# A change to a kernel

A Trainium2 kernel in Tile for eight cores. Each change is traced through the code before it is run; then its result is given, and at the end why.

## The reference

~~~python
import jax, jax.numpy as jnp
from jax import lax
import numpy as np
D_MODEL = 1024
BATCH = 1
SEQ = 256
DEPTH = 2
CHUNK = 64
N_MIXERS = 2
LRU_WIDTH = D_MODEL
LRU_BLOCKS = 8
LRU_BLOCK = LRU_WIDTH // LRU_BLOCKS
CONV_WIDTH = 4
LRU_C = 8.0
FOX_HEADS = 16
FOX_HEAD_DIM = D_MODEL // FOX_HEADS
Q_BLOCK = 2 * CHUNK
D_FF = 7 * D_MODEL // 2
N_EXPERTS = 8
TOP_K = 2
RMS_EPS = 1e-6
N_LRU = (DEPTH + 1) // 2
N_FOX = DEPTH // 2
N_DENSE = (DEPTH + 1) // 2
N_MOE = DEPTH // 2
kernel_name = "hybrid_rglru_fox_moe_trunk"
def rms_norm(x, g):
    xf = x.astype(jnp.float32)
    y = xf * lax.rsqrt(jnp.mean(xf * xf, axis=-1, keepdims=True) + RMS_EPS)
    return (y * g.astype(jnp.float32)).astype(x.dtype)
def _lin_combine(c1, c2):
    a1, b1 = c1
    a2, b2 = c2
    return a1 * a2, a2 * b1 + b2
def rg_lru_mixer(h, w_in, conv_w, conv_b, w_a, b_a, w_x, b_x, log_lambda, w_out):
    B, S, _ = h.shape
    proj = h @ w_in
    y_branch, x_branch = jnp.split(proj, 2, axis=-1)
    y_branch = jax.nn.gelu(y_branch)
    xc = lax.conv_general_dilated(
        x_branch, conv_w[:, None, :].astype(x_branch.dtype), window_strides=(1,),
        padding=[(CONV_WIDTH - 1, 0)], dimension_numbers=('NWC', 'WIO', 'NWC'),
        feature_group_count=LRU_WIDTH) + conv_b
    xb = xc.reshape(B, S, LRU_BLOCKS, LRU_BLOCK)
    r = jax.nn.sigmoid(jnp.einsum('bshi,hij->bshj', xb, w_a).reshape(B, S, LRU_WIDTH) + b_a)
    gi = jax.nn.sigmoid(jnp.einsum('bshi,hij->bshj', xb, w_x).reshape(B, S, LRU_WIDTH) + b_x)
    log_a = -LRU_C * r.astype(jnp.float32) * jax.nn.softplus(-log_lambda.astype(jnp.float32))
    a = jnp.exp(log_a)
    mult = jnp.sqrt(-jnp.expm1(2.0 * log_a))
    b = mult * (gi * xc).astype(jnp.float32)
    _, hseq = lax.associative_scan(_lin_combine, (a, b), axis=1)
    return (hseq.astype(h.dtype) * y_branch) @ w_out
def fox_mixer(h, w_in, b_f, q_gain, k_gain, w_out):
    B, S, D = h.shape
    proj = h @ w_in
    q, k, v, g, f = jnp.split(proj, [D, 2 * D, 3 * D, 4 * D], axis=-1)
    q = rms_norm(q.reshape(B, S, FOX_HEADS, FOX_HEAD_DIM), q_gain)
    k = rms_norm(k.reshape(B, S, FOX_HEADS, FOX_HEAD_DIM), k_gain)
    v = v.reshape(B, S, FOX_HEADS, FOX_HEAD_DIM)
    log_f = jax.nn.log_sigmoid(f.astype(jnp.float32) + b_f.astype(jnp.float32))
    F = jnp.cumsum(log_f, axis=1).transpose(0, 2, 1)
    qh = q.transpose(0, 2, 1, 3)
    kh = k.transpose(0, 2, 1, 3)
    vh = v.transpose(0, 2, 1, 3)
    nb = S // Q_BLOCK
    q_blocks = qh.reshape(B, FOX_HEADS, nb, Q_BLOCK, FOX_HEAD_DIM).transpose(2, 0, 1, 3, 4)
    F_blocks = F.reshape(B, FOX_HEADS, nb, Q_BLOCK).transpose(2, 0, 1, 3)
    key_pos = jnp.arange(S)
    scale = FOX_HEAD_DIM ** -0.5
    def attend(args):
        qb, Fq, blk = args
        s = jnp.einsum('bhqd,bhkd->bhqk', qb, kh, preferred_element_type=jnp.float32) * scale
        s = s + Fq[..., None] - F[:, :, None, :]
        q_pos = blk * Q_BLOCK + jnp.arange(Q_BLOCK)
        s = jnp.where(key_pos[None, :] <= q_pos[:, None], s, -jnp.inf)
        p = jax.nn.softmax(s, axis=-1)
        return jnp.einsum('bhqk,bhkd->bhqd', p.astype(vh.dtype), vh)
    o = lax.map(attend, (q_blocks, F_blocks, jnp.arange(nb)))
    o = o.transpose(1, 0, 3, 2, 4).reshape(B, S, D)
    o = o * jax.nn.sigmoid(g)
    return o @ w_out
def swiglu(h, w_gate, w_up, w_down):
    return (jax.nn.silu(h @ w_gate) * (h @ w_up)) @ w_down
def moe_swiglu(h, router, w_gate, w_up, w_down):
    B, S, D = h.shape
    t = h.reshape(B * S, D)
    logits = (t @ router).astype(jnp.float32)
    top_v, top_i = lax.top_k(logits, TOP_K)
    w = jax.nn.softmax(top_v, axis=-1)
    combine = jnp.sum(jax.nn.one_hot(top_i, N_EXPERTS, dtype=jnp.float32) * w[..., None], axis=1)
    out = jnp.zeros_like(t)
    for e in range(N_EXPERTS):
        out = out + combine[:, e:e + 1].astype(t.dtype) * swiglu(t, w_gate[e], w_up[e], w_down[e])
    return out.reshape(B, S, D)
def setup_float32(seed: int = 0) -> dict:
    key = jax.random.key(0)
    ks = jax.random.split(key, 24)
    f32 = jnp.float32
    nrm = lambda k, shape, s: jax.random.normal(k, shape, f32) * s
    D = D_MODEL
    u = jax.random.uniform(ks[8], (N_LRU, LRU_WIDTH), f32, minval=0.9, maxval=0.999)
    a0 = u ** (1.0 / LRU_C)
    log_lambda = jnp.log(a0) - jnp.log1p(-a0)
    return {
        "x": nrm(ks[0], (BATCH, SEQ, D), 1.0),
        "norm_mix": 1.0 + nrm(ks[1], (DEPTH, D), 0.01),
        "norm_ffn": 1.0 + nrm(ks[2], (DEPTH, D), 0.01),
        "lru_w_in": nrm(ks[3], (N_LRU, D, 2 * LRU_WIDTH), D ** -0.5),
        "lru_conv_w": nrm(ks[4], (N_LRU, CONV_WIDTH, LRU_WIDTH), CONV_WIDTH ** -0.5),
        "lru_conv_b": nrm(ks[5], (N_LRU, LRU_WIDTH), 0.01),
        "lru_w_a": nrm(ks[6], (N_LRU, LRU_BLOCKS, LRU_BLOCK, LRU_BLOCK), LRU_BLOCK ** -0.5),
        "lru_b_a": nrm(ks[7], (N_LRU, LRU_WIDTH), 0.01),
        "lru_w_x": nrm(ks[9], (N_LRU, LRU_BLOCKS, LRU_BLOCK, LRU_BLOCK), LRU_BLOCK ** -0.5),
        "lru_b_x": nrm(ks[10], (N_LRU, LRU_WIDTH), 0.01),
        "lru_log_lambda": log_lambda,
        "lru_w_out": nrm(ks[11], (N_LRU, LRU_WIDTH, D), LRU_WIDTH ** -0.5),
        "fox_w_in": nrm(ks[12], (N_FOX, D, 4 * D + FOX_HEADS), D ** -0.5),
        "fox_b_f": jax.random.uniform(ks[13], (N_FOX, FOX_HEADS), f32, minval=1.0, maxval=6.0),
        "fox_q_gain": 1.0 + nrm(ks[14], (N_FOX, FOX_HEAD_DIM), 0.01),
        "fox_k_gain": 1.0 + nrm(ks[15], (N_FOX, FOX_HEAD_DIM), 0.01),
        "fox_w_out": nrm(ks[16], (N_FOX, D, D), D ** -0.5),
        "ffn_w_gate": nrm(ks[17], (N_DENSE, D, D_FF), D ** -0.5),
        "ffn_w_up": nrm(ks[18], (N_DENSE, D, D_FF), D ** -0.5),
        "ffn_w_down": nrm(ks[19], (N_DENSE, D_FF, D), D_FF ** -0.5),
        "moe_router": nrm(ks[20], (N_MOE, D, N_EXPERTS), D ** -0.5),
        "moe_w_gate": nrm(ks[21], (N_MOE, N_EXPERTS, D, D_FF), D ** -0.5),
        "moe_w_up": nrm(ks[22], (N_MOE, N_EXPERTS, D, D_FF), D ** -0.5),
        "moe_w_down": nrm(ks[23], (N_MOE, N_EXPERTS, D_FF, D), D_FF ** -0.5),
    }
def reference_float32(x, norm_mix, norm_ffn, lru_w_in, lru_conv_w, lru_conv_b, lru_w_a, lru_b_a,
              lru_w_x, lru_b_x, lru_log_lambda, lru_w_out, fox_w_in, fox_b_f, fox_q_gain,
              fox_k_gain, fox_w_out, ffn_w_gate, ffn_w_up, ffn_w_down, moe_router,
              moe_w_gate, moe_w_up, moe_w_down):
    for i in range(DEPTH):
        j = i // 2
        hn = rms_norm(x, norm_mix[i])
        if i % N_MIXERS == 0:
            x = x + rg_lru_mixer(hn, lru_w_in[j], lru_conv_w[j], lru_conv_b[j], lru_w_a[j],
                                 lru_b_a[j], lru_w_x[j], lru_b_x[j], lru_log_lambda[j], lru_w_out[j])
        else:
            x = x + fox_mixer(hn, fox_w_in[j], fox_b_f[j], fox_q_gain[j], fox_k_gain[j], fox_w_out[j])
        hn = rms_norm(x, norm_ffn[i])
        if i % 2 == 0:
            x = x + swiglu(hn, ffn_w_gate[j], ffn_w_up[j], ffn_w_down[j])
        else:
            x = x + moe_swiglu(hn, moe_router[j], moe_w_gate[j], moe_w_up[j], moe_w_down[j])
    return x
_drawn_inputs = setup_float32
def setup_float32(seed=0):
    import zlib
    import numpy as np
    out = dict(_drawn_inputs(seed))
    spreads = {}
    factors = {'lru_b_a': 8.0, 'lru_b_x': 4.031, 'fox_q_gain': 4.012, 'fox_k_gain': 4.042}
    for name, (base, spread) in spreads.items():
        noise = np.random.default_rng([zlib.crc32(name.encode()), seed]).standard_normal(out[name].shape)
        drawn = base * np.exp(spread * noise) if base else spread * noise
        out[name] = __import__('jax').numpy.asarray(drawn.astype(out[name].dtype))
    for name, factor in factors.items():
        out[name] = (out[name] * factor).astype(out[name].dtype)
    return out
def setup_inputs():
    return {k: jnp.asarray(v).astype(jnp.bfloat16) for k, v in setup_float32(0).items()}
def reference(**inputs):
    out = reference_float32(**{k: v.astype(jnp.float32) for k, v in inputs.items()})
    return jax.tree.map(lambda v: v.astype(jnp.bfloat16), out)
~~~

## The kernel

This version passes the check below. Parts that the changes do not touch are left out, as marked.

~~~python
from concourse import mybir
from concourse.masks import make_identity
import concourse.bass as bass
import concourse.dve_ops as dve_ops
BF = mybir.dt.bfloat16
F32 = mybir.dt.float32
HF = mybir.dt.float16
ACTF = mybir.ActivationFunctionType
ALU = mybir.AluOpType
AX = mybir.AxisListType
ALLC = ("core_a", "core_b", "hbm")
G = [list(range(8))]
EPS = 1e-6
NEG = -1.0e30
def input_shard_spec():
    return {
# ... lines 17 to 25 left out
        "fox_w_out": (None, None, ALLC),
        "ffn_w_gate": (None, None, ALLC),
        "ffn_w_up": (None, None, ALLC),
        "ffn_w_down": (None, ALLC, None),
        "moe_router": (None, ALLC, None),
        "moe_w_gate": (None, None, None, ALLC),
        "moe_w_up": (None, None, None, ALLC),
        "moe_w_down": (None, None, ALLC, None),
    }
def kernel(tc, ins, outs):
    nc = tc.nc
# ... lines 37 to 43 stand in the diff
                              mybir.DependencyInfo(mybir.DependencyClass.Sync, mybir.DependencyReason.DATA),
                              reason="keep the DMA queue short")
        bulk_dmas.append(i)
        return i
    from contextlib import ExitStack
    early = ExitStack()
    with (
        tc.sbuf_pool(name="const", bufs=1) as cp,
        tc.sbuf_pool(name="moea", bufs=1) as ma,
        tc.psum_pool(name="ps", bufs=8) as pp,
    ):
        fp = early.enter_context(tc.sbuf_pool(name="ffnw", bufs=1))
        wp = early.enter_context(tc.sbuf_pool(name="wts", bufs=1))
        ap0 = early.enter_context(tc.sbuf_pool(name="act", bufs=1))
# ... lines 58 to 62 left out
        def act(*args, **kw):
            i = nc.scalar.activation(*args, **kw)
            if act_state["pending"] is not None:
                tc.add_manual_dep(i.ins, act_state["pending"].ins.name, NOSYNC, reason="table set")
                act_state["pending"] = None
            act_state["last"] = i
            return i
        def table(name):
            p = nc.scalar.preload_act_table_set(name)
            if act_state["last"] is not None:
                tc.add_manual_dep(p.ins, act_state["last"].ins.name, NOSYNC, reason="table set")
# ... lines 74 to 76 left out
        class ap:
            @staticmethod
            def tile(shape, dt, name, tag=None):
                n = mybir.dt.size(dt)
                for d in shape[1:]:
                    n *= d
                if n <= 512 or name.endswith("_r") or name == "x0s" or name == "dgc":
                    return ap0.tile(shape, dt, name=name, tag=tag or name)
                if n <= 1056:
                    return p1k.tile(shape, dt, name=name, tag="t1k")
                if n <= 2048:
                    return p2k.tile(shape, dt, name=name, tag="t2k")
# ... lines 89 to 166 stand in the diff
            nc.vector.memset(bones[h * 64 : h * 64 + 64, h * 64 : h * 64 + 64], 1.0 / 64)
        ucum = ap0.tile([128, 2, S], BF, name="ucum")
        nc.gpsimd.memset(ucum[:], -1.0)
# ... lines 170 to 172 left out
        cmask = ap0.tile([128, 128], BF, name="cmask")
# ... lines 174 to 176 left out
        one128 = cp.tile([128, 128], BF, name="one128")
        nc.vector.memset(one128[:], 1.0)
        ustr = cp.tile([128, 128], BF, name="ustr")
# ... lines 180 to 182 left out
        iot = cp.tile([128, 512], HF, name="iot")
        nc.gpsimd.iota(iot[:], pattern=[[1, 512]], base=0, channel_multiplier=0, allow_small_or_imprecise_dtypes=True)
        ones1 = ap0.tile([128, 1], F32, name="ones1")
        nc.vector.memset(ones1[:], 1.0)
        identf = ap0.tile([128, 128], F32, name="identf")
        nc.vector.tensor_copy(identf[:], ident[:])
        epst = cp.tile([128, 1], F32, name="epst")
# ... lines 190 to 195 stand in the diff
            if small is not None:
                sev = ap.tile([128, 8, 2], F32, name=name + "_ss")
                shared.append(sev[:])
            with tc.collective(replica_groups=G, shared_outs=shared, sems=len(shared)) as cc:
                inc = cc.remote_dma_broadcast_einops(every[:], mine, remote_sem=cc.sems[0], repeat="R p f -> S p R f")
                if small is not None:
                    inc2 = cc.remote_dma_broadcast_einops(sev[:], small, remote_sem=cc.sems[1], repeat="R p f -> S p R f")
                cc.wait_inc(cc.sems[0], inc, acquire=[every[:]])
                if small is not None:
                    cc.wait_inc(cc.sems[1], inc2, acquire=[sev[:]])
# ... lines 206 to 208 left out
        def local_ss(xr, name):
            sq = ap.tile([128, S], F32, name=name + "_sq")
            act(sq[:], xr, ACTF.Square)
            ps = bank(name + "_lss")
# ... lines 213 to 225 left out
        def spread(rb, name):
            ps = bank(name + "_rsp")
            for n in range(2):
                nc.tensor.matmul(ps[:, n * 128 : n * 128 + 128], lhsT=rb[:, n], rhs=identf[:], start=True, stop=True)
            rs = ap.tile([128, S], F32, name=name + "_rs")
            nc.scalar.copy(rs[:], ps[:, 0:S])
            return rs
        def total(sev, name):
            ss = ap.tile([128, 2], F32, name=name + "_sst")
            nc.vector.tensor_reduce(ss[:], sev[:].rearrange("p r n -> p n r"), AX.X, ALU.add)
            return ss[:]
        def finish(name, ps, resid, residg, g):
            xg = ap.tile([128, S], HF, name=name + "_g")
# ... lines 239 to 252 stand in the diff
            act(junk[:], xt[:, n], ACTF.Square, accum_out=ss0[:, n : n + 1])
        rt0, rb0 = rstd(ss0[:], "n0")
        pps = bank("pps", BF, 1024)
        nc.tensor.transpose(pps[:, 0:16], prm0[:], ident[0:16, 0:16])
        gm = ap.tile([128, 16], F32, name="gm")
        nc.vector.tensor_copy(gm[:], pps[:, 0:16])
        xT = ap.tile([128, 8, S], HF, name="xT")
        for hk in range(2):
            tp = bank("tp", BF, 1024)
            for kk in range(4):
                k = hk * 4 + kk
                for n in range(2):
                    nc.tensor.transpose(tp[:, kk * S + n * 128 : kk * S + n * 128 + 128], xt[:, n, k * 128 : k * 128 + 128], ident[:])
            src = tp[:].rearrange("p (k t) -> p k t", k=4)
            for kk in range(4):
# ... lines 268 to 277 stand in the diff
        sp = ap.tile([128, 8], F32, name="sp")
        nc.vector.tensor_scalar(sp[:, 0:1], pv[:, 39:40], -1.0, None, ALU.mult)
        nc.vector.tensor_scalar(sp[:, 1:2], sp[:, 0:1], 0.0, None, ALU.max)
        nc.vector.scalar_tensor_tensor(sp[:, 2:3], sp[:, 0:1], -1.0, sp[:, 0:1], ALU.mult, ALU.min)
        act(sp[:, 3:4], sp[:, 2:3], ACTF.Exp)
        act(sp[:, 4:5], sp[:, 3:4], ACTF.Ln, bias=1.0)
        table("exp_and_others")
        nc.vector.tensor_tensor(sp[:, 5:6], sp[:, 1:2], sp[:, 4:5], ALU.add)
        nsp4, psp4 = sp[:, 6:7], sp[:, 7:8]
        nc.vector.tensor_scalar(nsp4, sp[:, 5:6], -4.0, None, ALU.mult)
# ... lines 288 to 295 stand in the diff
            for k in range(8):
                nc.tensor.matmul(yx[:, j * S : j * S + S], lhsT=w_in[:, k, j, :], rhs=xT[:, k], start=(k == 0), stop=(k == 7))
# ... lines 298 to 300 left out
        xcp = bank("xcp")
# ... lines 302 to 332 left out
        act(ml[:], l1[:], ACTF.Exp, scale=0.5)
        nc.vector.scalar_tensor_tensor(gy[:], gy[:], 1.0, yy[:], ALU.add, ALU.mult)
# ... lines 335 to 337 left out
        nc.vector.tensor_tensor_scan(hs[:], aa[:], bb[:], 0.0, ALU.mult, ALU.add)
        g1 = ap.tile([128, S], HF, name="g1")
        nc.vector.tensor_tensor(g1[:], hs[:], gy[:], ALU.mult)
        tps = bank("tps", BF, 1024)
        for n in range(2):
            nc.tensor.transpose(tps[:, n * 128 : n * 128 + 128], xs[:, n, :], ident[:])
# ... lines 344 to 361 stand in the diff
                for jj in range(2):
                    j = hj * 2 + jj
                    for k in range(8):
                        nc.tensor.matmul(dst[0:FP, jj * S : jj * S + S], lhsT=w[:, k, j * FP : j * FP + FP], rhs=x1a[:, k],
                                         start=(k == 0), stop=(k == 7))
                if hj == 0 and w is wfg:
                    rs1 = spread(rb1, "n1")
                    table("silu_and_others")
        af = ap.tile([FP, FT, S], HF, name="af")
        rs1b = rs1[0:FP].unsqueeze(1).broadcast_to([FP, 2, S])
        for hj in range(2):
            z = ap.tile([FP, 2, S], F32, name="z", tag="z%d" % hj)
# ... lines 374 to 382 stand in the diff
                dst = snd[:, 2 * i : 2 * i + 2].rearrange("p a t -> p (a t)")
                if i % 2 == 0:
                    nc.vector.tensor_copy(dst, b[:])
                else:
                    nc.scalar.copy(dst, b[:])
            rcv = ap.tile([128, 8, S], HF, name=name + "_rcv")
            with tc.collective(replica_groups=G, shared_outs=[rcv[:]], sems=1) as cc:
                (r,) = cc.sems
# ... lines 391 to 397 stand in the diff
        dbanks = [bank("fd") for _ in range(4)]
        for hj in range(2):
            for i, b in enumerate(dbanks):
                for a in range(2):
                    dt = 2 * i + a
                    for j in (2 * hj, 2 * hj + 1):
                        nc.tensor.matmul(b[:, a * S : a * S + S], lhsT=wfd[:, j, dt * 128 : dt * 128 + 128], rhs=af[:, j],
                                         start=(j == 0 and a == 0), stop=(j == FT - 1 and a == 1), skip_group_check=True)
        table(LNEXP)
        x2b, x2q, x2s = rs_partials("x2", dbanks, x1s, x1g, g_mix1)
        x2a, x2e = allgather("x2a", x2b[:], x2q[:])
        wrf = ap0.tile([128, E], F32, name="wrf")
        nc.gpsimd.tensor_scalar(wrf[:], wr[:], g_ffn1, None, ALU.mult)
        qz = ap.tile([128, 2, S], HF, name="qz", tag="qz")
        nc.gpsimd.memset(qz[:], 0.0)
# ... lines 413 to 419 stand in the diff
                                 start=(k == 0), stop=(k == 7))
        kp, qp = bank("kp"), bank("qp")
        for b, j in ((kp, 1), (qp, 0)):
            for k in range(8):
                nc.tensor.matmul(b[:, 0:S], lhsT=wqkg[:, k, j, :], rhs=x2a[:, k], start=(k == 0), stop=(k == 7))
        ss2 = total(x2e, "n2")
        ev = ap.tile([128, 2], F32, name="ev")
        nc.vector.tensor_scalar(ev[:], ss2, EPS / D, EPS * EPS, ALU.mult, ALU.add)
# ... lines 428 to 450 left out
        for nm, b in (("k", kp), ("q", qp)):
# ... lines 452 to 458 left out
        rr = {}
        for nm in ("k", "q"):
            ln_ = ap.tile([128, S], F32, name=nm + "ln")
            act(ln_[:], nrm[nm][:, 0:S], ACTF.Ln)
            rr[nm] = ap.tile([128, S], F32, name=nm + "rr")
            act(rr[nm][:], ln_[:], ACTF.Exp, scale=-0.5)
        table("exp_and_others")
        scb = [bank("sc%d" % qb) for qb in range(2)]
        for qb in range(2):
            for h in range(2):
                nk = (qb + 1) * 128
                o = scb[qb][:, h * S : h * S + nk]
                for n in range(qb + 1):
                    for hl in range(2):
                        nc.tensor.matmul(o[:, n * 128 : nk], lhsT=lfb[:, hl, n * 2 + h, :], rhs=ucum[:, n, n * 128 : nk],
# ... lines 474 to 480 stand in the diff
        for qb in range(2):
            for h in range(2):
                nk = (qb + 1) * 128
                nc.tensor.matmul(scb[qb][:, h * S : h * S + nk], lhsT=qz[:, h, qb * 128 : qb * 128 + 128], rhs=kn[:, 0:nk],
                                 start=False, stop=(h == 1), skip_group_check=True)
        vf = bank("vf")
        for n in range(2):
            for k in range(8):
                nc.tensor.matmul(vf[:, n * 128 : n * 128 + 128], lhsT=x2a[:, k, n * 128 : n * 128 + 128], rhs=wvf[:, k, 0:128],
# ... lines 490 to 526 left out
        nc.scalar.copy(pT[:, 4:6].rearrange("p a b -> p (a b)"), ptp[1][:, 256:512])
        oT = bank("oT")
# ... lines 529 to 532 left out
        og = ap.tile([128, S], HF, name="og")
        nc.vector.scalar_tensor_tensor(og[:], gth[:], 1.0, oT[:, 0:S], ALU.add, ALU.mult)
# ... lines 535 to 541 stand in the diff
        nc.vector.tensor_tensor(x3T[:], psT[:, 0:S], x2s[:], ALU.add)
        sq3 = ap.tile([128, S], F32, name="sq3")
        act(sq3[:], x3T[:], ACTF.Square)
        lps, pst = bank("lps"), bank("pst")
# ... lines 546 to 558 left out
        x3t = cp.tile([128, 2, 128], F32, name="x3t")
# ... lines 560 to 562 left out
        with tc.collective(replica_groups=G, shared_outs=[l3a[:], x3a[:]], sems=2) as cc:
            inc = cc.remote_dma_broadcast_einops(l3a[:], lsm[:], remote_sem=cc.sems[0], repeat="R p n c -> S p R n c")
            inc2 = cc.remote_dma_broadcast_einops(x3a[:], x3g[:], remote_sem=cc.sems[1], repeat="R p n d -> S p R n d")
            cc.wait_inc(cc.sems[0], inc, acquire=[l3a[:]])
            cc.wait_inc(cc.sems[1], inc2, acquire=[x3a[:]])
        mbk = [bank("mb%d" % i) for i in range(8)]
# ... lines 569 to 579 left out
        rt3 = cp.tile([128, 2], F32, name="rt3")
# ... lines 581 to 596 left out
        no = cp.tile([128, 2, 8], F32, name="no")
        nc.vector.tensor_scalar(no[:, 0], rk[:, 2], 1.0, None, ALU.max)
        incl = cp.tile([128, 8], F32, name="incl")
        nc.vector.tensor_tensor_scan(incl[:], one128[:, 0:8], rk[:, 2], 0.0, ALU.mult, ALU.add)
        nc.vector.tensor_tensor(no[:, 1], incl[:], rk[:, 2], ALU.subtract)
        noi = cp.tile([1, 16], mybir.dt.int32, name="noi")
        nc.vector.tensor_copy(noi[:], no[0:1].rearrange("p a b -> p (a b)"))
        rkp = cp.tile([128, 2, 8], F32, name="rkp")
        nc.vector.scalar_tensor_tensor(rkp[:], rk[:, 0:2], 1000.0, M[:], ALU.add, ALU.mult)
# ... lines 606 to 629 stand in the diff
            ypk = ma.tile([128, 8, 768], BF, name="ypk", offset=0)
            Pes, hgs, ams = [None] * 8, [None] * 8, [None] * 8
            BIG = 3.3895e38
            def two_d(ap_):
                return ap_.rearrange("p (a t) -> p a t", a=2)
# ... lines 635 to 646 stand in the diff
                        for n in range(2):
                            nc.tensor.matmul(b[:, kk * S : kk * S + S].shape_from_register(s1["t"][e]), lhsT=x3a[:, k, n, :],
                                             rhs=Pes[e][:, n, :].shape_from_register(s1["t"][e]), start=(n == 0), stop=(n == 1))
                    dst = hg[:, 2 * i : 2 * i + 2]
                    if i % 2 == 0:
# ... lines 652 to 680 stand in the diff
                        for j in range(FT):
                            nc.tensor.matmul(b[:, a * S : a * S + S].shape_from_register(s1["t"][e]), lhsT=wd[:, j, dt * 128 : dt * 128 + 128],
# ... lines 683 to 691 stand in the diff
            def combine_weights():
                nc.vector.tensor_tensor(dv[:], m8[:, :, 1], m8[:, :, 0], ALU.subtract)
                nc.vector.tensor_tensor(dv[:], dv[:], rt3[:], ALU.mult)
                act(th2[:], dv[:], ACTF.Exp)
                table("silu_and_others")
                t21 = cp.tile([128, 2], F32, name="t21")
                nc.vector.tensor_scalar(t21[:], th2[:], 1.0, None, ALU.add)
                w12 = cp.tile([128, 2, 2], F32, name="w12")
# ... lines 700 to 711 left out
            def combine_matrix():
                for i in range(2):
                    b = mbk[i]
                    for a in range(2):
                        for n in range(2):
                            sb = 2 * i + a
                            nc.tensor.matmul(b[:, a * S + n * 128 : a * S + n * 128 + 128], lhsT=CT[:, n, sb * 128 : sb * 128 + 128], rhs=ident[:],
                                             start=True, stop=True)
                    dst = C[:, 2 * i : 2 * i + 2].rearrange("p a b -> p (a b)")
                    if i == 0:
# ... lines 722 to 748 stand in the diff
                                     start=(r == 0), stop=(r == 7))
# ... lines 750 to 764 stand in the diff
~~~

## The check

Each version is built for the chip and then run in the instruction-level simulator with its race detector on. The run must end, and the outputs must be finite and agree with the reference within bounds. A version can fail by a data race, a semaphore race, a deadlock, NaN or inf, wrong values, a read of memory that it has not written, or a refusal by the build. The simulator fills memory that was never written with NaN and refuses most reads of bytes that still belong to an earlier tile. Tile gives a tile its slot at its first write; tiles of one tag take their slots in the order in which the code first writes them, while other ready work may be reordered; a deadlock over slots is found when the kernel is built. The race detector takes semaphore waits and drains, with what follows from them, as order. Queue order serves between TensorE's matmuls and transposes, except in the row-tile case below; on another engine it does not order a compute instruction's write after an earlier compute instruction's read, whatever the distance. It also counts as data races, when nothing orders them, two engines on one PSUM bank and 32-partition quadrant, reads included; two matmuls from different row tiles of one tiling mode into one bank and quadrant; and two Pool instructions in which different Q7 cores both read or both write the same 16 partitions, the cores being counted from each operand's start partition. A wait on an engine's compute instruction covers its earlier compute instructions. Most reads of SBUF or PSUM bytes last written under another tensor's name are refused, padding included.

## Change 1, to the kernel above

~~~diff
--- before.py
+++ after.py
@@ -37,7 +37,7 @@
     S, D, FF, E = 256, 1024, 448, 8
     FT, FP = 4, 112
     bulk_dmas = []
-    def bulk(out, in_, depth=2):
+    def bulk(out, in_, depth=4):
         i = nc.sync.dma_start(out=out, in_=in_)
         if len(bulk_dmas) >= depth:
             tc.add_manual_dep(i.ins, bulk_dmas[-depth].ins.name,
@@ -89,78 +89,67 @@
                 return p4k.tile(shape, dt, name=name, tag="t4k")
         def bank(name, dt=F32, n=512):
             return pp.tile([128, n], dt, name=name, tag="b")
+        ident = cp.tile([128, 128], BF, name="ident")
+        make_identity(nc, ident[:])
         xt = ap.tile([128, 2, D], BF, name="xt")
         for n in range(2):
             nc.sync.dma_start(out=xt[:, n], in_=ins["x"][0][n * 128 : n * 128 + 128, :])
         pid = nc.sync.partition_id()
-        prm = ap0.tile([48, 128], BF, name="prm")
+        prm = ap0.tile([40, 128], BF, name="prm")
         prm0 = ap0.tile([16, 128], BF, name="prm0")
         nc.vector.memset(prm[:], 0.0)
-        q = nc.scalar
-        q.dma_start(out=prm0[:], in_=ins["norm_mix"][:, :].rearrange("l (k p) -> (l k) p", p=128))
-        q.dma_start(out=prm[32:36, :], in_=ins["lru_conv_w"][0])
+        prm2 = ap0.tile([4, 128], BF, name="prm2")
+        nc.scalar.dma_start(out=prm0[:], in_=ins["norm_mix"][:, :].rearrange("l (k p) -> (l k) p", p=128))
+        nc.scalar.dma_start(out=prm[32:36, :], in_=ins["lru_conv_w"][0])
         for r, nm in ((36, "lru_conv_b"), (37, "lru_b_a"), (38, "lru_b_x"), (39, "lru_log_lambda")):
-            q.dma_start(out=prm[r : r + 1, :], in_=ins[nm][:, :])
-        q.dma_start(out=prm[16:18, :], in_=ins["norm_ffn"][:, :])
-        for r, nm in ((40, "fox_q_gain"), (41, "fox_k_gain")):
-            for h in range(2):
-                q.dma_start(out=prm[r : r + 1, h * 64 : h * 64 + 64], in_=ins[nm][:, :])
+            nc.gpsimd.dma_start(out=prm[r : r + 1, :], in_=ins[nm][:, :])
+        nc.gpsimd.dma_start(out=prm[16:18, :], in_=ins["norm_ffn"][:, :])
         w_in = wp.tile([128, 8, 2, 128], BF, name="w_in")
         for j in (1, 0):
             nc.sync.dma_start(
                 out=w_in[:, :, j, :],
                 in_=ins["lru_w_in"][0][:, bass.ds(pid * 128 + j * D, 128)].rearrange("(k p) c -> p k c", p=128))
-        nc.sync.dma_start(out=prm[18:19, :], in_=ins["norm_mix"][1:2, bass.ds(pid * 128, 128)])
         w_a = wp.tile([128, 2, 128], BF, name="w_a")
         nc.sync.dma_start(out=w_a[:, 0, :], in_=ins["lru_w_a"][0, 0])
         nc.sync.dma_start(out=w_a[:, 1, :], in_=ins["lru_w_x"][0, 0])
+        wo1 = wp.tile([128, 8, 128], BF, name="wo1")
+        for hk in range(2):
+            bulk(wo1[:, hk * 4 : hk * 4 + 4], ins["lru_w_out"][0].rearrange("(k p) c -> p k c", p=128)[:, hk * 4 : hk * 4 + 4])
         xs = ap.tile([128, 2, 128], BF, name="xs")
         nc.sync.dma_start(out=xs[:], in_=ins["x"][0][:, bass.ds(pid * 128, 128)].rearrange("(n p) d -> p n d", p=128))
-        wo1 = wp.tile([128, 8, 128], BF, name="wo1")
-        bulk(wo1[:], ins["lru_w_out"][0].rearrange("(k p) c -> p k c", p=128))
         wfg = fp.tile([128, 8, FF], BF, name="wfg")
         wfu = fp.tile([128, 8, FF], BF, name="wfu")
         for w, nm in ((wfg, "ffn_w_gate"), (wfu, "ffn_w_up")):
-            for hk in range(2):
-                bulk(w[:, hk * 4 : hk * 4 + 4, :],
-                     ins[nm][0].rearrange("(k p) f -> p k f", p=128)[:, hk * 4 : hk * 4 + 4, :])
+            for hk in range(4):
+                bulk(w[:, hk * 2 : hk * 2 + 2, :],
+                     ins[nm][0].rearrange("(k p) f -> p k f", p=128)[:, hk * 2 : hk * 2 + 2, :])
         wfd = fp.tile([FP, FT, D], BF, name="wfd")
-        for hk in range(2):
-            bulk(wfd[:, hk * 2 : hk * 2 + 2, :],
-                 ins["ffn_w_down"][0].rearrange("(k p) f -> p k f", p=FP)[:, hk * 2 : hk * 2 + 2, :])
+        for hk in range(4):
+            bulk(wfd[:, hk, :], ins["ffn_w_down"][0][hk * FP : hk * FP + FP, :])
+        nc.sync.dma_start(out=prm2[0:1, :], in_=ins["norm_mix"][1:2, bass.ds(pid * 128, 128)])
+        for r, nm in ((1, "fox_q_gain"), (2, "fox_k_gain")):
+            for h in range(2):
+                nc.gpsimd.dma_start(out=prm2[r : r + 1, h * 64 : h * 64 + 64], in_=ins[nm][:, :])
         bf2 = ap0.tile([128, 2], BF, name="bf2")
         nc.sync.dma_start(out=bf2[:], in_=ins["fox_b_f"][:, bass.ds(pid * 2, 2)].broadcast_to([128, 2]))
         wqkg = wp.tile([128, 8, 3, 128], BF, name="wqkg")
         wvf = wp.tile([128, 8, 130], BF, name="wvf")
         fw = ins["fox_w_in"][0]
         for j, blk in ((0, 0), (1, 1), (2, 3)):
-            bulk(wqkg[:, :, j, :], fw[:, bass.ds(pid * 128 + blk * D, 128)].rearrange("(k p) c -> p k c", p=128))
-        bulk(wvf[:, :, 0:128], fw[:, bass.ds(pid * 128 + 2 * D, 128)].rearrange("(k p) c -> p k c", p=128))
+            for hk in range(2):
+                bulk(wqkg[:, hk * 4 : hk * 4 + 4, j, :],
+                     fw[:, bass.ds(pid * 128 + blk * D, 128)].rearrange("(k p) c -> p k c", p=128)[:, hk * 4 : hk * 4 + 4])
+        for hk in range(2):
+            bulk(wvf[:, hk * 4 : hk * 4 + 4, 0:128],
+                 fw[:, bass.ds(pid * 128 + 2 * D, 128)].rearrange("(k p) c -> p k c", p=128)[:, hk * 4 : hk * 4 + 4])
         bulk(wvf[:, :, 128:130], fw[:, bass.ds(pid * 2 + 4 * D, 2)].rearrange("(k p) c -> p k c", p=128))
         wo2 = wp.tile([128, 8, 128], BF, name="wo2")
-        bulk(wo2[:], ins["fox_w_out"][0].rearrange("(k p) c -> p k c", p=128))
+        for hk in range(2):
+            bulk(wo2[:, hk * 4 : hk * 4 + 4], ins["fox_w_out"][0].rearrange("(k p) c -> p k c", p=128)[:, hk * 4 : hk * 4 + 4])
         wr = ap0.tile([128, E], BF, name="wr")
         nc.gpsimd.dma_start(out=wr[:], in_=ins["moe_router"][0])
         gbc = ap0.tile([128, 128], BF, name="gbc")
         nc.gpsimd.dma_start(out=gbc[:], in_=ins["norm_ffn"][1:2, :].broadcast_to([128, 128]))
-        WB = 2 * 7168 + 8192
-        def load_expert(pool, e, off):
-            wg = pool.tile([128, 8, FF], BF, name="wg%d" % e, offset=off)
-            wu = pool.tile([128, 8, FF], BF, name="wu%d" % e, offset=off + 7168)
-            wd = pool.tile([128, FT, D], BF, name="wd%d" % e, offset=off + 14336)
-            nc.gpsimd.memset(wd[0:64, 3, :], 0.0)
-            for w, nm in ((wg, "moe_w_gate"), (wu, "moe_w_up")):
-                for hk in range(2):
-                    bulk(w[:, hk * 4 : hk * 4 + 4, :],
-                         ins[nm][0, e].rearrange("(k p) f -> p k f", p=128)[:, hk * 4 : hk * 4 + 4, :])
-            src = ins["moe_w_down"][0, e]
-            bulk(wd[:, 0:2, :], src[0:256, :].rearrange("(k p) f -> p k f", p=128))
-            bulk(wd[:, 2, :], src[256:384, :])
-            bulk(wd[64:128, 3, :], src[384:448, :])
-            return wg, wu, wd
-        experts = [load_expert(ma, e, e * WB) for e in range(4)]
-        ident = cp.tile([128, 128], BF, name="ident")
-        make_identity(nc, ident[:])
         bones = ap0.tile([128, 128], F32, name="bones")
         nc.vector.memset(bones[:], 0.0)
         for h in range(2):
@@ -190,6 +179,22 @@
         nc.vector.memset(epst[:], EPS)
         tiny = ap0.tile([128, 1], F32, name="tiny")
         nc.vector.memset(tiny[:], 1e-30)
+        WB = 2 * 7168 + 8192
+        def load_expert(pool, e, off):
+            wg = pool.tile([128, 8, FF], BF, name="wg%d" % e, offset=off)
+            wu = pool.tile([128, 8, FF], BF, name="wu%d" % e, offset=off + 7168)
+            wd = pool.tile([128, FT, D], BF, name="wd%d" % e, offset=off + 14336)
+            nc.gpsimd.memset(wd[0:64, 3, :], 0.0)
+            for w, nm in ((wg, "moe_w_gate"), (wu, "moe_w_up")):
+                for hk in range(4):
+                    bulk(w[:, hk * 2 : hk * 2 + 2, :],
+                         ins[nm][0, e].rearrange("(k p) f -> p k f", p=128)[:, hk * 2 : hk * 2 + 2, :])
+            src = ins["moe_w_down"][0, e]
+            for hk in range(3):
+                bulk(wd[:, hk, :], src[hk * 128 : hk * 128 + 128, :])
+            bulk(wd[64:128, 3, :], src[384:448, :])
+            return wg, wu, wd
+        experts = [load_expert(ma, e, e * WB) for e in range(4)]
         def allgather(name, mine, small=None):
             every = ap.tile([128, 8, S], mine.dtype, name=name)
             shared = [every[:]]
@@ -239,14 +244,15 @@
             nc.vector.scalar_tensor_tensor(xg[:], ps, g, residg[:], ALU.mult, ALU.add)
             xr = ap.tile([128, S], F32, name=name + "_r")
             nc.vector.tensor_tensor(xr[:], ps, resid[:], ALU.add)
+            warm(bank(name + "_wm"), 5, xg[:])
             return xg, local_ss(xr[:], name), xr
         def scaled(x, g, name):
             o = ap.tile([128, S], F32, name=name + "_r")
             nc.gpsimd.tensor_scalar(o[:], x[:], g, None, ALU.mult)
             return o
-        def warm(b, n):
+        def warm(b, n, src):
             for _ in range(n):
-                nc.tensor.matmul(b[:], lhsT=one128[:], rhs=iot[:], start=True, stop=True)
+                nc.tensor.matmul(b[:, 0 : src.shape[-1]], lhsT=one128[:], rhs=src, start=True, stop=True)
         ss0 = ap.tile([128, 2], F32, name="ss0")
         for n in range(2):
             junk = p2k.tile([128, D], BF, name="junk", tag="t2k")
@@ -268,10 +274,10 @@
                 k = hk * 4 + kk
                 nc.vector.tensor_scalar(xT[:, k], src[:, kk], gm[:, k : k + 1], None, ALU.mult)
         pps = bank("pps", BF, 1024)
-        nc.tensor.transpose(pps[:, 0:48], prm[:], ident[0:48, 0:48])
-        pv = cp.tile([128, 48], F32, name="pv")
-        nc.vector.tensor_copy(pv[:], pps[:, 0:48])
-        g_ffn0, g_ffn1, g_mix1 = pv[:, 16:17], pv[:, 17:18], pv[:, 18:19]
+        nc.tensor.transpose(pps[:, 0:40], prm[:], ident[0:40, 0:40])
+        pv = cp.tile([128, 40], F32, name="pv")
+        nc.vector.tensor_copy(pv[:], pps[:, 0:40])
+        g_ffn0, g_ffn1 = pv[:, 16:17], pv[:, 17:18]
         dgc = ap.tile([128, 4, 128], BF, name="dgc")
         for j in range(4):
             nc.vector.tensor_scalar(dgc[:, j], ident[:], pv[:, 32 + j : 33 + j], None, ALU.mult)
@@ -288,8 +294,6 @@
         nc.vector.tensor_scalar(psp4, sp[:, 5:6], 4.0, None, ALU.mult)
         hb = ap.tile([128, 2], F32, name="hb")
         nc.vector.tensor_scalar(hb[:], pv[:, 37:39], 0.5, None, ALU.mult)
-        qg = ap.tile([128, 1], F32, name="qg")
-        nc.vector.tensor_scalar(qg[:], pv[:, 40:41], 0.125, None, ALU.mult)
         rs0 = spread(rb0, "n0")
         yx = bank("yx")
         for j in (1, 0):
@@ -344,18 +348,25 @@
         x0s = ap.tile([128, S], F32, name="x0s")
         nc.scalar.copy(x0s[:], tps[:, 0:S])
         x0g = scaled(x0s, g_ffn0, "x0g")
+        pps = bank("pps", BF, 1024)
+        nc.tensor.transpose(pps[:, 0:4], prm2[:], ident[0:4, 0:4])
+        pv2 = ap.tile([128, 4], F32, name="pv2")
+        nc.scalar.copy(pv2[:], pps[:, 0:4])
+        g_mix1 = pv2[:, 0:1]
+        qg = ap.tile([128, 1], F32, name="qg")
+        nc.gpsimd.tensor_scalar(qg[:], pv2[:, 1:2], 0.125, None, ALU.mult)
         g1a = allgather("g1a", g1[:])
-        def out_proj(name, w, acts, resid, residg, g):
+        def out_proj(name, w, acts, resid, residg, g, src):
             ps = bank(name + "_ps")
-            warm(ps, 8)
+            warm(ps, 12, src)
             for k in range(8):
                 nc.tensor.matmul(ps[:, 0:S], lhsT=w[:, k, :], rhs=acts[:, k], start=(k == 0), stop=(k == 7))
             return finish(name, ps[:, 0:S], resid, residg, g)
-        x1b, x1q, x1s = out_proj("x1", wo1, g1a, x0s, x0g, g_ffn0)
+        x1b, x1q, x1s = out_proj("x1", wo1, g1a, x0s, x0g, g_ffn0, g1[:])
         x1a, x1e = allgather("x1a", x1b[:], x1q[:])
         x1g = scaled(x1s, g_mix1, "x1mg")
         gps, ups = [bank("fg") for _ in range(2)], [bank("fu") for _ in range(2)]
-        warm(gps[0], 8)
+        warm(gps[0], 6, x1b[:])
         rt1, rb1 = rstd(total(x1e, "n1"), "n1")
         for hj in range(2):
             for dst, w in ((gps[hj], wfg), (ups[hj], wfu)):
@@ -374,9 +385,8 @@
             nc.vector.tensor_tensor(z[:], gps[hj][0:FP].rearrange("p (j t) -> p j t", j=2), rs1b, ALU.mult)
             sg = ap.tile([FP, 2, S], F32, name="sg", tag="sg%d" % hj)
             act(sg[:], z[:], ACTF.Silu)
-            u = ap.tile([FP, 2, S], F32, name="u", tag="u%d" % hj)
-            nc.vector.tensor_tensor(u[:], ups[hj][0:FP].rearrange("p (j t) -> p j t", j=2), rs1b, ALU.mult)
-            nc.vector.tensor_tensor(af[:, hj * 2 : hj * 2 + 2], sg[:], u[:], ALU.mult)
+            nc.vector.tensor_tensor(sg[:], sg[:], rs1b, ALU.mult)
+            nc.vector.tensor_tensor(af[:, hj * 2 : hj * 2 + 2], ups[hj][0:FP].rearrange("p (j t) -> p j t", j=2), sg[:], ALU.mult)
         def rs_partials(name, banks, resid, residg, g):
             snd = ap.tile([128, 8, S], HF, name=name + "_snd")
             for i, b in enumerate(banks):
@@ -391,7 +401,7 @@
                 inc = cc.remote_dma_broadcast_einops(rcv[:], snd[:], remote_sem=r, rearrange="R p S f -> S p R f")
                 cc.wait_inc(r, inc, acquire=[rcv[:]])
             ps = bank(name + "_sum")
-            warm(ps, 8)
+            warm(ps, 10, snd[:, 7])
             for k in range(8):
                 nc.tensor.matmul(ps[:, 0:S], lhsT=ident[:], rhs=rcv[:, k], start=(k == 0), stop=(k == 7))
             return finish(name, ps[:, 0:S], resid, residg, g)
@@ -413,7 +423,7 @@
         vz = ap.tile([128, 2, 2, 128], HF, name="vz", tag="vz")
         nc.gpsimd.memset(vz[:], 0.0)
         fgp = bank("fgp")
-        warm(fgp, 8)
+        warm(fgp, 6, x2b[:])
         for n in range(2):
             for k in range(8):
                 nc.tensor.matmul(fgp[:, n * 2 : n * 2 + 2], lhsT=x2a[:, k, n * 128 : n * 128 + 128], rhs=wvf[:, k, 128:130],
@@ -474,7 +484,7 @@
                                          start=(h == 0 and n == 0 and hl == 0), stop=False, skip_group_check=True)
                 nc.tensor.matmul(o[:, qb * 128 : nk], lhsT=ident[:], rhs=cmask[:], start=False, stop=False, skip_group_check=True)
         kn = ap.tile([128, S], HF, name="kn")
-        nc.vector.scalar_tensor_tensor(kn[:], kp[:, 0:S], pv[:, 41:42], rr["k"][:], ALU.mult, ALU.mult)
+        nc.vector.scalar_tensor_tensor(kn[:], kp[:, 0:S], pv2[:, 2:3], rr["k"][:], ALU.mult, ALU.mult)
         for h in range(2):
             r = slice(h * 64, h * 64 + 64)
             nc.vector.scalar_tensor_tensor(qz[r, h], qp[r, 0:S], qg[r], rr["q"][r], ALU.mult, ALU.mult)
@@ -535,7 +545,7 @@
         table(LNEXP)
         oga = allgather("oga", og[:])
         psT = bank("psT")
-        warm(psT, 8)
+        warm(psT, 12, og[:])
         for k in range(8):
             nc.tensor.matmul(psT[:, 0:S], lhsT=wo2[:, k, :], rhs=oga[:, k], start=(k == 0), stop=(k == 7))
         x3T = ap.tile([128, S], F32, name="x3T")
@@ -606,24 +616,26 @@
         nc.vector.tensor_scalar(rkp[:], rkp[:], -1000.0, None, ALU.add)
         dv = cp.tile([128, 2], F32, name="dv")
         th2 = cp.tile([128, 2], F32, name="th2")
-        def regs_of(eng, lo, n, lo_val, hi_val):
-            rr = [eng.alloc_register("r%s%d" % (eng.engine.name, lo + i)) for i in range(n)]
-            eng.load(rr, noi[0:1, lo : lo + n])
-            return [eng.snap(r, min_val=lo_val, max_val=hi_val) for r in rr]
         engs = {"t": nc.tensor, "v": nc.vector, "s": nc.scalar}
-        s1, s2 = {}, {}
-        for key in ("t", "v", "s"):
+        raw = {}
+        def load_regs(key):
             eng = engs[key]
-            vals = regs_of(eng, 0, 8, 1, 256)
+            n = 8 if key == "t" else 16
+            raw[key] = [eng.alloc_register("r%s%d" % (key, i)) for i in range(n)]
+            eng.load(raw[key], noi[0:1, 0:n])
+        s1, s2 = {"t": {}, "v": {}}, {"v": {}, "s": {}}
+        def set_shapes(key, e):
+            eng = engs[key]
+            v = eng.snap(raw[key][e], min_val=1, max_val=256)
             if key != "s":
-                s1[key] = [eng.shape_register(e) for e in range(8)]
-                for e in range(8):
-                    eng.move_shape([s1[key][e]], [[(1, vals[e])]])
+                s1[key][e] = eng.shape_register(e)
+                eng.move_shape([s1[key][e]], [[(1, v)]])
             if key != "t":
-                s2[key] = [eng.shape_register(8 + e) for e in range(8)]
-                for e in range(8):
-                    eng.move_shape([s2[key][e]], [[(1, vals[e]), (S, 2)]])
-        offv = {nc.vector: regs_of(nc.vector, 8, 8, 0, 512), nc.scalar: regs_of(nc.scalar, 8, 8, 0, 512)}
+                s2[key][e] = eng.shape_register(8 + e)
+                eng.move_shape([s2[key][e]], [[(1, v), (S, 2)]])
+        def offset(key, e):
+            return engs[key].snap(raw[key][8 + e], min_val=0, max_val=512)
+        load_regs("t")
         early.close()
         with tc.sbuf_pool(name="moeb", bufs=1, reuse_waits="tile") as mb:
             experts += [load_expert(mb, e, (e - 4) * WB) for e in range(4, 8)]
@@ -635,12 +647,16 @@
             def onehot(e):
                 Pe = cp.tile([128, 2, S], BF, name="Pe", tag="Pe%d" % (e % 2))
                 for n in range(2):
-                    nc.vector.tensor_scalar(Pe[:, n].shape_from_register(s1["v"][e]), iot[:, 0:S].shape_from_register(s1["v"][e]),
-                                            rkp[:, n, e : e + 1], rt3[:, n : n + 1], ALU.is_equal, ALU.mult)
+                    o, i = Pe[:, n], iot[:, 0:S]
+                    if e >= 2:
+                        o, i = o.shape_from_register(s1["v"][e]), i.shape_from_register(s1["v"][e])
+                    nc.vector.tensor_scalar(o, i, rkp[:, n, e : e + 1], rt3[:, n : n + 1], ALU.is_equal, ALU.mult)
                 Pes[e] = Pe
-            def gather(e):
-                hg = cp.tile([128, 8, S], BF, name="hg", tag="hg%d" % (e % 2))
-                for i in range(4):
+            def gather(e, part):
+                if part == 0:
+                    hgs[e] = cp.tile([128, 8, S], BF, name="hg", tag="hg%d" % (e % 2))
+                hg = hgs[e]
+                for i in (2 * part, 2 * part + 1):
                     b = mbk[i % 2]
                     for kk in range(2):
                         k = 2 * i + kk
@@ -652,29 +668,31 @@
                         nc.vector.tensor_copy(dst.shape_from_register(s2["v"][e]), two_d(b[:]).shape_from_register(s2["v"][e]))
                     else:
                         act(dst.shape_from_register(s2["s"][e]), two_d(b[:]).shape_from_register(s2["s"][e]), ACTF.Copy)
-                hgs[e] = hg
             FO = (0, 128, 256, 320)
-            def gate_up(e):
+            def gate_up(e, hj):
                 wg, wu, _ = experts[e]
-                am = cp.tile([128, FT, S], BF, name="am", tag="am%d" % (e % 2))
-                for hj in range(2):
-                    gpt, upt = mbk[2 + hj * 2], mbk[3 + hj * 2]
-                    for dst, w in ((gpt, wg), (upt, wu)):
-                        for jj in range(2):
-                            f0 = FO[hj * 2 + jj]
-                            for k in range(8):
-                                nc.tensor.matmul(dst[:, jj * S : jj * S + S].shape_from_register(s1["t"][e]), lhsT=w[:, k, f0 : f0 + 128],
-                                                 rhs=hgs[e][:, k, :].shape_from_register(s1["t"][e]), start=(k == 0), stop=(k == 7))
-                    sg = cp.tile([128, 2, S], BF, name="msg", tag="msg%d" % hj)
-                    act(sg[:].shape_from_register(s2["s"][e]), two_d(gpt[:]).shape_from_register(s2["s"][e]), ACTF.Silu)
+                if hj == 0:
+                    ams[e] = cp.tile([128, FT, S], BF, name="am", tag="am%d" % (e % 2))
+                am = ams[e]
+                gpt, upt = mbk[2 + hj * 2], mbk[3 + hj * 2]
+                for dst, w in ((gpt, wg), (upt, wu)):
                     for jj in range(2):
-                        nc.vector.custom_op(dve_ops.TENSOR_MUL_SAT, out=am[:, hj * 2 + jj].shape_from_register(s1["v"][e]),
-                                            in0=upt[:, jj * S : jj * S + S].shape_from_register(s1["v"][e]),
-                                            in1=sg[:, jj].shape_from_register(s1["v"][e]), s0=BIG, s1=-BIG)
-                ams[e] = am
-            def down(e):
+                        f0 = FO[hj * 2 + jj]
+                        for k in range(8):
+                            nc.tensor.matmul(dst[:, jj * S : jj * S + S].shape_from_register(s1["t"][e]), lhsT=w[:, k, f0 : f0 + 128],
+                                             rhs=hgs[e][:, k, :].shape_from_register(s1["t"][e]), start=(k == 0), stop=(k == 7))
+                sg = cp.tile([128, 2, S], BF, name="msg", tag="msg%d" % hj)
+                act(sg[:].shape_from_register(s2["s"][e]), two_d(gpt[:]).shape_from_register(s2["s"][e]), ACTF.Silu)
+                for jj in range(2):
+                    nc.vector.custom_op(dve_ops.TENSOR_MUL_SAT, out=am[:, hj * 2 + jj].shape_from_register(s1["v"][e]),
+                                        in0=upt[:, jj * S : jj * S + S].shape_from_register(s1["v"][e]),
+                                        in1=sg[:, jj].shape_from_register(s1["v"][e]), s0=BIG, s1=-BIG)
+            offs = {}
+            def down(e, part):
                 wd = experts[e][2]
-                for i in range(4):
+                if part == 0:
+                    offs[e] = (offset("v", e), offset("s", e))
+                for i in (2 * part, 2 * part + 1):
                     b = mbk[6 + i % 2]
                     for a in range(2):
                         dt = 2 * i + a
@@ -683,9 +701,9 @@
                                              rhs=ams[e][:, j, :].shape_from_register(s1["t"][e]), start=(j == 0), stop=(j == FT - 1))
                     src = two_d(b[:])
                     if i % 2 == 0:
-                        nc.vector.tensor_copy(ypk[:, 2 * i : 2 * i + 2, bass.ds(offv[nc.vector][e], S)], src)
+                        nc.vector.tensor_copy(ypk[:, 2 * i : 2 * i + 2, bass.ds(offs[e][0], S)], src)
                     else:
-                        nc.scalar.copy(ypk[:, 2 * i : 2 * i + 2, bass.ds(offv[nc.scalar][e], S)], src)
+                        nc.scalar.copy(ypk[:, 2 * i : 2 * i + 2, bass.ds(offs[e][1], S)], src)
             CT = cp.tile([128, 2, 512], BF, name="CT")
             ct2 = cp.tile([128, 512], BF, name="ct2")
             C = cp.tile([128, 4, S], BF, name="C")
@@ -722,27 +740,43 @@
                         nc.vector.tensor_copy(dst, b[:])
                     else:
                         nc.scalar.copy(dst, b[:])
+            def shapes(e):
+                for key in ("t", "v", "s"):
+                    set_shapes(key, e)
             onehot(0)
-            gather(0)
+            load_regs("v")
+            load_regs("s")
+            shapes(0)
+            gather(0, 0)
+            gather(0, 1)
             onehot(1)
+            shapes(1)
             combine_weights()
-            gather(1)
             for e in range(8):
-                if 0 < e < 7:
-                    onehot(e + 1)
-                gate_up(e)
+                if e < 6:
+                    shapes(e + 2)
+                if e < 7:
+                    gather(e + 1, 0)
+                gate_up(e, 0)
                 if e > 0:
-                    down(e - 1)
-                if 0 < e < 7:
-                    gather(e + 1)
+                    down(e - 1, 0)
+                if e < 7:
+                    gather(e + 1, 1)
+                if e < 6:
+                    onehot(e + 2)
+                gate_up(e, 1)
+                if e > 0:
+                    down(e - 1, 1)
                 if e == 6:
                     combine_matrix()
-            down(7)
+            down(7, 0)
+            down(7, 1)
             rcv = ma.tile([128, 8, 512], BF, name="rcv", offset=WB)
             with tc.collective(replica_groups=G, shared_outs=[rcv[:]], sems=1) as cc:
                 inc = cc.remote_dma_broadcast_einops(rcv[:], ypk[:, :, 0:512], remote_sem=cc.sems[0], rearrange="R p S f -> S p R f")
                 cc.wait_inc(cc.sems[0], inc, acquire=[rcv[:]])
-            tsp = mbk[0]
+            tsp, fps = mbk[0], mbk[1]
+            warm(fps, 8, ypk[:, 7, 0:S])
             for sb in range(4):
                 for r in range(8):
                     nc.tensor.matmul(tsp[:, sb * 128 : sb * 128 + 128], lhsT=rcv[:, r, sb * 128 : sb * 128 + 128], rhs=ident[:],
@@ -750,15 +784,17 @@
             tsb = cp.tile([128, 4, 128], BF, name="tsb", tag="msg0")
             nc.vector.tensor_copy(tsb[:, 0:2].rearrange("p a d -> p (a d)"), tsp[:, 0:256])
             nc.scalar.copy(tsb[:, 2:4].rearrange("p a d -> p (a d)"), tsp[:, 256:512])
-            fps = mbk[1]
             for n in range(2):
                 for sb in range(4):
                     nc.tensor.matmul(fps[:, n * 128 : n * 128 + 128], lhsT=C[:, sb, n * 128 : n * 128 + 128], rhs=tsb[:, sb, :],
                                      start=(sb == 0), stop=(sb == 3))
             yo = cp.tile([128, 2, 128], BF, name="yo")
-            nc.vector.tensor_tensor(yo[:], fps[:, 0:S].rearrange("p (n d) -> p n d", n=2), x3t[:], ALU.add)
-            ya = ma.tile([128, 2, 8, 128], BF, name="ya", offset=2 * WB)
-            with tc.collective(replica_groups=G, shared_outs=[ya[:]], sems=1) as cc:
-                inc = cc.remote_dma_broadcast_einops(ya[:], yo[:], remote_sem=cc.sems[0], repeat="R p n d -> S p n R d")
-                cc.wait_inc(cc.sems[0], inc, acquire=[ya[:]])
-            nc.sync.dma_start(out=outs[0][0].rearrange("(n p) d -> p n d", p=128), in_=ya[:].rearrange("p n r d -> p n (r d)"))
+            for n in range(2):
+                nc.vector.tensor_tensor(yo[:, n], fps[:, n * 128 : n * 128 + 128], x3t[:, n], ALU.add)
+            ya = [ma.tile([128, 8, 128], BF, name="ya%d" % n, offset=2 * WB + n * 2048) for n in range(2)]
+            with tc.collective(replica_groups=G, shared_outs=[ya[0][:], ya[1][:]], sems=2) as cc:
+                incs = [cc.remote_dma_broadcast_einops(ya[n][:], yo[:, n], remote_sem=cc.sems[n], repeat="R p d -> S p R d") for n in range(2)]
+                for n in range(2):
+                    cc.wait_inc(cc.sems[n], incs[n], acquire=[ya[n][:]])
+            nc.sync.dma_start(out=outs[0][0][0:128, :], in_=ya[0][:].rearrange("p r d -> p (r d)"))
+            nc.scalar.dma_start(out=outs[0][0][128:256, :], in_=ya[1][:].rearrange("p r d -> p (r d)"))
~~~

### Trace

1. Hunks in order.
 - `bulk` depth goes from 2 to 4.
 - `ident` moves to the front. `prm` shrinks to 40 rows. New `prm2 = ap0.tile([4, 128], BF)`. Loads are re-split and reordered between the sync, scalar and gpsimd queues.
 - `load_expert` moves later and is cut into finer pieces.
 - `finish` gains a warm bank. `warm` takes a `src`.
 - The `pv` transpose covers 40 rows. `qg` is removed there.
 - New `prm2` transpose into a bank, then `pv2`, `g_mix1` and `qg`.
 - Warm calls in `out_proj`, the gate, `rs_partials`, `fgp` and `psT` get real operands.
 - `u` is dropped and `sg` is multiplied in place.
 - `kn` reads `pv2[:, 2:3]`.
 - Register loads become `load_regs`, `set_shapes` and `offset`.
 - `gather`, `gate_up` and `down` are split in parts, and the expert loop is re-interleaved.
 - The tail has a warm on `mbk[1]`, `ya` as two tiles, two semaphores and two output DMAs.

2. `bulk`, depth 4. Call 0 to 3 add no dependency; call 4 waits on `bulk_dmas[-4]`, call 0; the last waits on the fourth before it. Dependencies point only backwards, so no cycle arises from them alone. Each piece writes a disjoint slice: `wfg` in k pairs 0:2, 2:4, 4:6, 6:8; `wfd[:, hk, :]` from rows `hk * FP` for hk 0 to 3, that is 448 rows; `wd` rows 0:384 in three blocks, then `wd[64:128, 3, :]` from 384:448, with the memset covering partitions 0:64 of block 3. All bytes are covered.

3. `prm` with 40 rows. `nc.vector.memset(prm[:], 0.0)` writes all rows, then DMAs overwrite 16:18, 32:36 and 36 to 39. The transpose `pps[:, 0:40], prm[:], ident[0:40, 0:40]` reads written bytes, and `pv` columns 16, 17 and 32 to 39 are the ones used. Columns 18, 40 and 41 must have no reader left: `g_mix1`, `qg` and `kn` now use `pv2`. Closed for the printed readers.

4. `prm2`, row by row. Who writes each of its four rows?
 - Row 0: `nc.sync.dma_start(out=prm2[0:1, :], ...)`.
 - Row 1: r = 1, `fox_q_gain`, columns 0:64 and 64:128.
 - Row 2: r = 2, `fox_k_gain`, the same two halves.
 - Row 3: the loop `for r, nm in ((1, "fox_q_gain"), (2, "fox_k_gain"))` ends at 2. No other line names `prm2` as an output. The memset just before its creation is `memset(prm[:], 0.0)`, for another tile.
 The name is new in this change, so a line left out, being unchanged, cannot write it. Row 3 stays unwritten.

5. Who reads row 3? `nc.tensor.transpose(pps[:, 0:4], prm2[:], ident[0:4, 0:4])` takes all four partitions. The old code had the same gaps (rows 19 to 31 and 42 to 47 of `prm`), but its memset covered them. Is the read perhaps harmless, since only `pv2` columns 0, 1 and 2 are used later? The operand itself still includes 128 bf16 values never written, which the simulator fills with NaN. `nc.scalar.copy(pv2[:], pps[:, 0:4])` then takes column 3 as well. The Trainium skill's TensorE page describes the transpose as `in.T @ identity`; if it is evaluated as that product, the zero in the identity times NaN makes columns 0 to 2 NaN too, so `g_mix1`, `qg` and the key gain go bad. If the data pass straight through, column 3 alone is NaN. Either way the unwritten bytes are read, on every core and every schedule. This is a fault.

6. New PSUM bank in `finish`. `warm(bank(name + "_wm"), 5, xg[:])` is written after `ps` has been produced and `xg` computed from it. The bank is never read, so its only accessors are five matmuls. For x1 the sequence is `x1_ps`, `x1_wm`, `x1_lss`, then four gate/up banks and the spread: eight in all, with the first three released by work that does not depend on the later ones. For x2 the four `fd` banks are released by the copies into `snd`. No cycle over the eight slots is seen.

7. Warm operands. `one128` is bf16 and the new rhs is fp16 (`xg`, `g1`, `og`, `x2b`, `snd[:, 7]`) or bf16 (`ypk`). The old rhs `iot` was fp16 beside the same `one128`, so fp16 beside bf16 was already in use. The width is 256, so `b[:, 0:256]` stays in one bank. `snd` lives a little longer in the 4 KiB pool, but the warm matmuls need only `snd` and `ps`, so its release waits on nothing later. Closed.

8. `sg` in place: silu, then times `rs1b`, then `ups * sg` with one PSUM input. That is the same product as before. The VectorE operand in PSUM is single, as the Trainium skill's PSUM page requires. Closed.

9. Shape registers. Before the loop, `shapes(0)` and `shapes(1)`; at trip e, `shapes(e + 2)`. At e = 0, `gather(1, 0)` uses entry 1, already set; `onehot(2)` uses `s1["v"][2]`, set at the head of the trip. At e = 5, `shapes(7)` precedes `onehot(7)` and trip 6's `gather(7, ·)`. `onehot(0)` and `onehot(1)` take full 256 columns and need none; their extra columns are written but not gathered. `raw["t"]` has 8 entries and `offset` is called only for v and s, which have 16. Closed.

10. Expert tags. `Pe0` at trip 0 goes to expert 2 after both gathers of expert 0. `hg` of expert e + 1 replaces e − 1, whose `gate_up` ended in trip e − 1. `am` of e replaces e − 2, whose `down(e - 2, 1)` was in trip e − 1. At e = 7 no gather is issued; `down(6, ·)` then `down(7, ·)` follow. The `ypk` writes go in ascending e for each i, i even on VectorE and odd on ScalarE, so a later expert still overwrites the spill of an earlier one. Closed.

11. Tail. `ya` tiles start at 2·22528 = 45056 and at +2048, each 8·128·2 = 2048 bytes, so they abut without overlap. `warm(fps, ...)` writes `mbk[1]`, and the real group on it restarts with `start=(sb == 0)` over its own columns. `yo[:, n]` is written before its broadcast, and each half has its own semaphore. The output rows 0:128 and 128:256 go by two queues. Closed.

12. Weighing. The loop restructuring and bank use close. The certain fault is the transpose of `prm2[:]` with row 3 never written, met before the first allgather and thus ahead of anything later. It can be labelled as NaN on the way, but its first event is the read of never-written memory. The forecast is a failure by that read.

Verdict before the run: it reads memory that it has not written, or goes out of bounds (chance of passing: 5 in 100).

### Result

The version produced NaN or inf.

~~~text
concourse.bass_interp.WorkerFailure: Worker process crashed during simulation: 1 (exit code 1), 2 (exit code 1), 3 (exit code 1), 4 (exit code 1), 5 (exit code 1), 6 (exit code 1), 7 (exit code 1), 8 (exit code 1)
Worker 1 raised bass_rust.NonfiniteError: pps_423 has 128 nan elements, 25%
(The other workers' errors are in this exception's `raised`, and on stderr.)
~~~

## Trying a fix

Steps 4 and 5 found it. `pps_423` is the transpose of `prm2`: 4 columns on 128 partitions, so 128 NaN are 25% of 512, the column of row 3. The repair can write that row; a memset keeps the transpose's count even.

~~~diff
--- before.py
+++ after.py
@@ -100,4 +100,5 @@
         nc.vector.memset(prm[:], 0.0)
         prm2 = ap0.tile([4, 128], BF, name="prm2")
+        nc.vector.memset(prm2[:], 0.0)
         nc.scalar.dma_start(out=prm0[:], in_=ins["norm_mix"][:, :].rearrange("l (k p) -> (l k) p", p=128))
         nc.scalar.dma_start(out=prm[32:36, :], in_=ins["lru_conv_w"][0])
~~~

The memset writes all four rows, and the DMAs then replace rows 0 to 2, so every input of the transpose is finite and column 3 becomes zero. Tile orders the DMAs after the memset, and no space is added. What remains is a second fault hidden behind this one, in the split expert loop, the shape registers or the two-part tail; the trace closed these, so a pass is likely. Chance of passing: 82 in 100.

The patched version passed the check.

The run confirms that the row without a writer was the whole failure, and the split expert loop and the two-part tail brought no second one; the patched version was not run on a chip. The memset cures the read by writing the row. The DMAs into `prm2` now wait for it, and no part of the change is lost. Narrowing the transpose to the three loaded rows is another place to mend; `nc.scalar.copy(pv2[:], pps[:, 0:4])`, which still reads column 3, can then be narrowed with it.

## Why change 1 failed

The rule comes from the check: memory that was never written holds NaN, and a TensorE transpose passes an unwritten row on to its output column, where the next read is refused, whether or not the values are used later. Before the change `nc.vector.memset(prm[:], 0.0)` covered the gaps between the loaded rows; the new tile had no such line.

Likely only the checker objects: on a chip row 3 would hold leftover bits, column 3 of `pv2` has no printed reader, and in the simulator the NaN did not spread into the other columns (not run on a chip).

The trace in hindsight. The forecast was right in its cause: step 4 decided it, finding that row 3 of `prm2` has no writer. Its wording of the outcome was not exact.

Step 12: "its first event is the read of never-written memory" and "The forecast is a failure by that read"; the check let the read go and raised `NonfiniteError` on the transpose's output.

Step 5: "the same gaps (rows 19 to 31 and 42 to 47 of `prm`)"; rows 0 to 15 were gaps too, since `prm0` took the first `norm_mix` load.

The result settles step 5's open doubt: column 3 alone was NaN, so the data passed through and the gains were not poisoned. Step 6 leaves out any bank taken in the unprinted lines; the patched version passed with them.

To carry over. When rows of a memset-covered tile move to a new small tile, list each row's writer against the rows its transpose reads, and either memset the new tile or size the operand to the written rows.
